# A change to a kernel

A Trainium2 kernel in raw Bass. Each change is traced through the code before it is run; then its result is given, and at the end why.

## The inputs

From the reference program:

~~~python
D_MODEL = 1024
BATCH = 1
SEQ = 512
DEPTH = 1
FOX_HEADS = 4
FOX_HEAD_DIM = D_MODEL // 16
RET_HEADS = 4
RET_HEAD_DIM = D_MODEL // 16
GDN_HEADS = 4
GDN_HEAD_DIM = D_MODEL // 8
FOX_WIDTH = FOX_HEADS * FOX_HEAD_DIM
RET_WIDTH = RET_HEADS * RET_HEAD_DIM
GDN_WIDTH = GDN_HEADS * GDN_HEAD_DIM
D_MIX = FOX_WIDTH + RET_WIDTH + GDN_WIDTH
Q_BLOCK = 128
RET_CHUNK = 128
GDN_CHUNK = 64
CONV_WIDTH = 4
RET_ANGLE_BASE = 10000.0
N_GROUPS = 4
EXPERTS_PER_GROUP = 8
TOP_K_EXPERTS = 2
EXPERT_FF = D_MODEL // 4
NORM_EPS = 1e-6
IN_SPLITS = (FOX_WIDTH, FOX_WIDTH, FOX_WIDTH, FOX_HEADS,
             RET_WIDTH, RET_WIDTH, RET_WIDTH, RET_WIDTH,
             GDN_WIDTH, GDN_WIDTH, GDN_WIDTH, GDN_WIDTH, GDN_HEADS, GDN_HEADS)
D_IN = sum(IN_SPLITS)
kernel_name = "hybrid_fox_retnet_gdn_hmoe"
F32 = jnp.float32
~~~

The reference program's inputs, by name, type and shape:

~~~text
x: float32 [1, 512, 1024]
norm1_w: float32 [1, 1024]
w_in: float32 [1, 1024, 3852]
fox_forget_bias: float32 [1, 4]
gdn_conv_w: float32 [1, 4, 1536]
gdn_a_log: float32 [1, 4]
gdn_dt_bias: float32 [1, 4]
gdn_norm_w: float32 [1, 128]
w_out: float32 [1, 1024, 1024]
norm2_w: float32 [1, 1024]
router_group_w: float32 [1, 1024, 4]
router_group_b: float32 [1, 4]
router_expert_w: float32 [1, 1024, 32]
router_expert_b: float32 [1, 4, 8]
expert_w1: float32 [1, 4, 8, 1024, 256]
expert_w3: float32 [1, 4, 8, 1024, 256]
expert_w2: float32 [1, 4, 8, 256, 1024]
final_norm_w: float32 [1024]
~~~

## The kernel

This version passes the check below. Parts that the changes do not touch are left out, as marked.

~~~python
from contextlib import ExitStack
import math
import numpy as np
import concourse.bass as bass
from concourse import mybir
F32 = mybir.dt.float32
F32R = mybir.dt.float32r
BF16 = mybir.dt.bfloat16
I32 = mybir.dt.int32
U32 = mybir.dt.uint32
ACT = mybir.ActivationFunctionType
ALU = mybir.AluOpType
AX_X = mybir.AxisListType.X
P = 128
D = 1024
S = 512
T = S // P
KC = D // P
HK = KC // 2
NH = 4
HD = 64
# ... lines 22 to 29 left out
TURNED = [u // 2 % 2 for u in range(PAIRS)]
HALVES = [(u + PAIRS, u) if TURNED[u] else (u, u + PAIRS) for u in range(PAIRS)]
# ... lines 32 to 38 stand in the diff
WMAX = 260
GROUPS = [("n", "zb", GZ + 260, 260), ("n", "fv", FV, 260),
# ... lines 41 to 44 left out
GIDX = {g[1]: i for i, g in enumerate(GROUPS)}
NIN = len(GROUPS)
GR_IN = 2 * NIN
# ... lines 48 to 56 left out
for _g, (_n, _i, _parts, _, _, _, _kind) in enumerate(GRANULES):
    _at += _i < _parts - 1
    PART_DONE[_g] = _at if _i < _parts - 1 else ("y", _n, (2 if _n == NIN else T - 1) if _kind == "n" else 1)
# ... lines 60 to 66 stand in the diff
AFTER[14].append(("ss", 0))
AFTER[15] += [("ssT", 0), ("dec", 0), ("dec", 1)]
AFTER[16] += [("ss", 1), ("kt", 0), ("kt", 1), ("ssT", 1), ("kt", 2), ("ktv", 0), ("ktv", 1), ("ktv", 2), ("decx", 0)]
# ... lines 70 to 80 left out
TILES = (0, 1, 3, 2)
LAST_ROUND = (3, 0, 1, 2)
FOX = [(0, t) for t in range(T)] + [(1, t) for t in TILES]
NFOX = len(FOX)
KSTEPS = NFOX + 2
WS = {1: 1, 3: 2, 5: 3}
OO = {0: 0, 2: 1, 4: 2, 6: 3}
RS = {0: (0, 0), 1: (0, 2), 3: (2, 0), 4: (2, 2)}
RO = {2: 0, 5: 1}
RT = {3: 0, 6: 1}
MT = [4, 5, 6, 7, 2, 3]
PW = [S - j * P for j in range(T)]
POFF = [sum(PW[:j]) for j in range(T)]
def tensor_orders():
    a, b = [], []
    for g in range(GR_IN):
# ... lines 97 to 99 left out
        for task in AFTER[g]:
# ... lines 101 to 112 left out
            elif task[0] == "lv":
                _, pr, lv = task
# ... lines 115 to 150 left out
BANK = {}
# ... lines 152 to 157 left out
        BANK[_name] = (_base + _b, _uses[_b])
# ... lines 159 to 164 left out
CONST = {}
# ... lines 166 to 171 left out
NCONST = _at
RING = 4096
NSTAY = CONST["tri"][0]
# ... lines 175 to 216 left out
def build(nc, consts, x, turned, lead, w_in, foxb, alog, dtb, gnw, w_out, n2w, rgw, rgb, rew, reb,
          ew1, ew3, ew2, fnw, out):
    KB = 1024
    BASE = RING + 128
    C0 = 1056
    R1 = 29 * KB
    R2 = R1 + 32 * KB
    RM = R2 + 29 * KB
    R7 = RM + 16 * KB
    R8 = R7 + 12 * KB
    R9 = R8 + 12 * KB
    R5 = R9 + 20 * KB
    R4 = R5 + 8 * KB
    R3 = R4 + 20 * KB
    with ExitStack() as ctx:
        def at(name, shape, offset, dt=F32):
            return nc.alloc_sbuf_tensor_at(name, shape, dt, offset=BASE + offset)
        def sem(name):
            return ctx.enter_context(nc.semaphore(name))
        arena = ctx.enter_context(nc.sbuf_tensor("arena", [P, (229344 - BASE) // 4 - 16], F32))
        CT = at("CT", [P, NCONST], C0)
# ... lines 238 to 255 left out
        PRB = at("PRB", [P, NG + NE], q0 + 128)
# ... lines 257 to 263 stand in the diff
        hHi = at("hHi", [P, KC, S], R1, F32R)
        hLo = at("hLo", [P, KC, S], R1 + 16 * KB, F32R)
        gsz = HK * WMAX * 4
# ... lines 267 to 279 left out
        X0 = at("X0", [P, T, D], RM)
# ... lines 281 to 284 left out
        oret = at("oret", [P, T, 256], R7)
        osq = at("osq", [P, T, 256], R7 + 4 * KB)
        fqT = at("fqT", [P, 2, S], R8)
        fkT = at("fkT", [P, 2, S], R8 + 4 * KB)
# ... lines 289 to 292 left out
        xt0 = at("xt0", [P, KC, S], R3 + 16 * KB)
        cacc = [at(f"cacc{i}", [P, S], R9 + (8 + 2 * i) * KB) for i in range(2)]
# ... lines 295 to 298 left out
        FX = [R9 + (8 + 2 * i) * KB for i in range(6)] + [R1 + (20 + 2 * i) * KB for i in range(6)]
# ... lines 300 to 305 stand in the diff
            return [at(f"{name}{i}", [P, NH, P], R4 + (slot * 2 + i) * 2 * KB) for i in range(2)]
        Nm, Xm, Um, Ym, Dm = (pair(n, i) for i, n in enumerate(("Nm", "Xm", "Um", "Ym", "Dm")))
# ... lines 308 to 318 left out
        St = at("St", [P, NH, P], R4 + 18 * KB)
# ... lines 320 to 322 left out
        kbg = at("kbg", [P, T, NH, P], R3 + 24 * KB)
        ktail = at("ktail", [P, T, NH, P], R3 + 32 * KB)
        gsq = [at(f"gsq{t}", [P, NH, P], R3 + (8 + 2 * t) * KB) for t in range(T)]
# ... lines 326 to 328 left out
        ssx, rx = keep[:, 0:4], keep[:, 4:8]
        egl = keep[:, 8:24]
        mx, nmx, rs, ri = keep[:, 24:40], keep[:, 40:56], keep[:, 56:72], keep[:, 72:88]
# ... lines 332 to 344 left out
        ssk, ssq, rks, br, bgr, etr = (sml(512 + 16 * i, 16) for i in range(6))
# ... lines 346 to 356 stand in the diff
        cum_done = sem("cum_done"); rows_done = sem("rows_done"); cexp_done = sem("cexp_done")
        vb_done = sem("vb_done"); s_bw = sem("s_bw"); s_cB = sem("s_cB"); s_gB = [sem(f"s_gB{t}") for t in range(T)]; xe_done = sem("xe_done")
        sq_done = sem("sq_done"); root_done = sem("root_done"); ss_read = sem("ss_read"); kt_done = sem("kt_done")
        d_raw = sem("d_raw"); d_exp = sem("d_exp"); og_done = sem("og_done"); or_done = sem("or_done"); ds_ready = sem("ds_ready")
        di_ready = sem("di_ready"); qg_ready = sem("qg_ready")
# ... lines 362 to 368 stand in the diff
        def psum(name):
            return pb[BANK[name][0]]
        TIGHT, LATE = GR_IN - 5, GR_IN + 4
# ... lines 372 to 390 left out
        def wait_full(e, name):
            b, n = BANK[name]
            e.wait_ge(full[b], n + 1)
        def wait_read(e, name):
            b, n = BANK[name]
            e.wait_ge(free[b], n + 1)
        def release(ins, name):
            return ins.then_inc(free[BANK[name][0]], 1)
        tcol = {"v0": 8, "v1": 10, "k0": 4, "k1": 6, "q0": 0, "q1": 2}
        CONVN = {"v0": 0, "v1": 2, "k0": 4, "k1": 6, "q0": 8, "q1": 10}
# ... lines 401 to 438 left out
        zt = at("zt", [P, D], R3 + 32 * KB)
# ... lines 440 to 453 left out
        yd = nc.dram_tensor("yd", [2 * S, D], F32, kind="Internal")
# ... lines 455 to 469 left out
        s_zero = sem("s_zero"); zero_set = sem("zero_set"); gw_ready = sem("gw_ready"); tok_ready = sem("tok_ready"); rows_half = sem("rows_half"); first_half = sem("first_half"); w3_half = sem("w3_half"); fn_full = sem("fn_full"); w1_half = sem("w1_half")
# ... lines 471 to 473 left out
        acc_done = sem("acc_done")
        ssf_done = sem("ssf_done"); fin_done = sem("fin_done")
        def third(p, u):
            return p * (6 if u % 3 == 0 else 5) + u // 3
        def passes(e, unit, start):
# ... lines 479 to 481 left out
            with e.Fori(0, n) as p:
                for u in range(PAIRS):
                    unit(p, u)
                e.sem_inc(pass_done, 1)
# ... lines 486 to 490 left out
        block = ctx.enter_context(nc.Block())
# ... lines 492 to 506 stand in the diff
                             src[chunks[0] * P:(chunks[-1] + 1) * P, c0:c0 + w].rearrange("(c p) n -> p c n", p=P)
                             ).then_inc(raw_full[g % 3], 16)
            granule(0)
# ... lines 510 to 515 left out
            tokens(1)
# ... lines 517 to 524 stand in the diff
                             (PRB[:, 0:NG], rgb[0:1, :].broadcast_to([P, NG])),
# ... lines 526 to 531 stand in the diff
                sp.dma_start(cbd.ap()[1], rowsG).then_inc(s_bw, 16)
            def keys_in():
                for h in range(NH):
                    sp.dma_start(cB8[:, h, :].rearrange("p (t n) -> p t n", t=T),
                                 cbd.ap()[0:1].rearrange("o (t h) p -> o h t p", h=NH)[:, h].broadcast_to([P, T, P])
                                 ).then_inc(s_cB, 16)
            def rows_in(t):
# ... lines 539 to 545 stand in the diff
                if g == 13:
# ... lines 547 to 549 left out
                if 13 <= g < 13 + T:
# ... lines 551 to 558 stand in the diff
                sp.dma_start(w1[u % 4][:, :, :].rearrange("p a n -> p (a n)"), ew1[u]).then_inc(w1_full[u % 4], 16)
# ... lines 560 to 563 left out
            sp.wait_ge(scores_read, 1)
            load_w3(3)
            wait_full(sp, ("rB", 1))
# ... lines 567 to 569 left out
            sp.wait_ge(gsq_read, 1)
            residual(2)
            residual(3)
            wait_full(sp, ("fO", NFOX - 1))
# ... lines 574 to 615 left out
            with sp.Fori(0, n) as p:
                for u in range(PAIRS - 3):
                    U = p * PAIRS + u
# ... lines 619 to 644 left out
            for t in range(T):
                sp.dma_start(yt[t][:, :, :], yd.ap().rearrange("(k t p) d -> t p k d", k=2, p=P)[t]).then_inc(s_y[t], 16)
# ... lines 647 to 653 left out
        def _(pe):
            order = {0: list(ORDER_A), 1: list(ORDER_B)}
            def begin(name):
                b, n = BANK[name]
                assert order[b // 4].pop(0) == name, name
                if n:
                    pe.wait_ge(free[b], n)
                return pb[b]
            def end(ins, name):
# ... lines 663 to 670 stand in the diff
                    name = ("y", n, b)
                    if ready is not None:
                        ready(b)
                    ps = begin(name) if at == 0 else psum(name)
                    for c, kc in enumerate(chunks):
# ... lines 676 to 683 stand in the diff
                            terms = ((hi[:, c, ch], hHi[:, kc, :]), (hi[:, c, ch], hLo[:, kc, :]),
                                     (lo[:, c, ch], hHi[:, kc, :]))
                        for i, (l, r) in enumerate(terms):
                            m = pe.matmul(o, l, r, start=(at == 0 and c == 0 and i == 0),
                                          stop=(at == parts - 1 and kc == chunks[-1] and i == 2), skip_group_check=True)
                    if at == parts - 1:
                        end(m, name)
                    if at < parts - 1 and b == (tiles[-1] if kind == "n" else 1):
                        m.then_inc(half_used, 1)
                    if between is not None:
                        between(b)
            def first_granule():
                n, _, _, chunks, _, w, _ = GRANULES[0]
                hi, lo = high_of(0), low_of(0)
                tiles = [begin(("y", n, b)) for b in range(T)]
                pe.wait_ge(first_low, 1)
                for c, kc in enumerate(chunks):
                    pe.wait_ge(xlo_done, kc + 1)
                    if c == HK // 2:
# ... lines 703 to 710 stand in the diff
                ps = begin(name)
# ... lines 712 to 721 left out
            def mm(o, l, r):
# ... lines 723 to 730 stand in the diff
                    pe.wait_ge(silu_done, h + 1)
                    four(k, lambda t, o: pe.transpose(o, vS[h % 2][:, t * P:(t + 1) * P], ident))
                elif k[0] == "gcum":
                    pe.wait_ge(gates_done, 1)
                    ps = begin(k)
                    mm(ps[:, 0:16], tri, gg)
                    mm(ps[:, 16:32], ones, gg)
                    pe.matmul(ps[:, 32:48], tri, lf, start=True, stop=False)
# ... lines 739 to 754 left out
                elif k[0] == "prep":
                    t = k[1]
                    tk = slice(t * P, (t + 1) * P)
# ... lines 758 to 765 left out
                elif k[0] == "lv":
                    _, pr, lv = k
# ... lines 768 to 797 left out
            for g in range(GR_IN):
# ... lines 799 to 802 left out
                for k in AFTER[g]:
                    task(k)
            for i in range(4):
# ... lines 806 to 815 stand in the diff
                    w = (t + 1) * P
                    two = [begin(("fS", k, i)) for i in range(2)]
# ... lines 818 to 822 left out
                if k in WS:
                    n = WS[k]
                    wait_read(pe, ("Sp", n - 1))
# ... lines 826 to 851 left out
                if k in RO:
                    pr = RO[k]
# ... lines 854 to 864 left out
                if k in RT:
                    pr = RT[k]
                    wait_read(pe, ("rO", pr))
                    four(("rB", pr), lambda t, o: pe.transpose(o, oretT[pr][:, t * P:(t + 1) * P], ident))
                if 1 <= k <= NFOX:
                    pr, t = FOX[k - 1]
                    for i in range(2):
                        name = ("fT", k - 1, i)
                        pe.wait_ge(pf_ready, 2 * k - 1 + i)
# ... lines 874 to 877 left out
                if k >= 2:
                    pr, t = FOX[k - 2]
# ... lines 880 to 889 left out
            for k in range(NFOX):
                step(k)
            def attention_tile(b):
# ... lines 893 to 899 stand in the diff
                        pe.wait_ge(mixr_done, 1)
# ... lines 901 to 1091 left out
        def weight_high(e, g):
# ... lines 1093 to 1099 left out
            e.activation(high_of(g), raw_of(g), ACT.Copy).then_inc(whi_done, 1)
        @block.scalar
        def _(act):
# ... lines 1103 to 1106 left out
                act.wait_ge(act_self, cnt[0])
            act.dma_start(lead_in[:, :], lead).then_inc(s_lead, 16)
# ... lines 1109 to 1118 stand in the diff
            for c in range(HK):
                high_part(c)
            weight_high(act, 1)
            for c in range(HK, KC):
                high_part(c)
# ... lines 1124 to 1132 stand in the diff
                    for t in range(T):
# ... lines 1134 to 1140 stand in the diff
                        elif what == "zb":
                            cp(mix[:, t, GW + 260:D], ps[:, 0:252])
                            i = cp(GAB[:, t, :], ps[:, 252:260])
                        elif what == "za":
                            i = cp(mix[:, t, GW:GW + 260], ps[:, 0:260])
                        elif what == "rg":
                            i = cp(mix[:, t, 256:GW], ps[:, 0:256])
                        else:
                            i = cp({"rq": rq, "rk": rk, "rv": rv}[what][:, t, :], ps[:, 0:256])
# ... lines 1150 to 1168 stand in the diff
                            if h >= 2:
                                act.wait_ge(vb_done, h - 1)
                        else:
                            dst = (kT if what[0] == "k" else qT)[:, h, :]
                        act.activation(dst, cacc[i % 2][:, :], ACT.Silu).then_inc(silu_done, 1)
                        if b == 0 and what != "q1":
                            weight_high(act, 2 * n + 4)
                        if what[0] != "v":
                            act.wait_ge(silu_done, i + 1)
                            act.activation(nrm[i - 4][:, :], dst, ACT.Square).then_inc(sq_done, 1)
            def task(k):
                if k[0] == "evac":
                    evac(k[1])
                elif k[0] == "gates":
# ... lines 1183 to 1185 left out
                    act.activation(ea, PAL[:, :], ACT.Exp).then_inc(gexp_done, 1)
# ... lines 1187 to 1226 left out
            def decay_rows(t0):
                for t in (t0, t0 + 1):
                    act.activation(gB[t], gB[t], ACT.Exp).then_inc(xe_done, 1)
            for g in range(GR_IN):
# ... lines 1231 to 1234 left out
                for k in AFTER[g]:
                    task(k)
                    if k == ("fin", 0):
# ... lines 1238 to 1243 stand in the diff
                name = ("rT", i)
                wait_full(act, name)
                release(act.activation((rqT if i < 2 else rkT)[:, i % 2, :], psum(name)[:, :], ACT.Copy), name)
            for k in range(KSTEPS):
                if k < NFOX:
                    pr, t = FOX[k]
# ... lines 1250 to 1259 stand in the diff
                    name = ("o", n)
                    wait_full(act, name)
                    j = act.activation(kbg[:, n, :, :], psum(name)[:, :].rearrange("p (h n) -> p h n", h=NH), ACT.Copy)
# ... lines 1263 to 1272 left out
                if 1 <= k <= NFOX:
                    pr, t = FOX[k - 1]
                    for i in range(2):
                        name = ("fT", k - 1, i)
                        wait_full(act, name)
                        if k >= 3:
                            wait_full(act, ("fO", k - 3))
# ... lines 1280 to 1284 left out
                if k == KSTEPS - 1:
                    act.wait_ge(ssr_done, 1)
                    act.activation(ssn, ssn, ACT.Sqrt, scale=1.0 / P, bias=eps).then_inc(rtr_done, 1)
                    act.wait_ge(ssr_done, 2)
                    act.activation(ssx4, ssx4, ACT.Sqrt, scale=1.0 / HD, bias=eps).then_inc(rtr_done, 1)
                if k >= 2:
# ... lines 1291 to 1301 stand in the diff
            def squares_and_columns(n):
                for t in range(T):
                    wait_read(act, ("y", NIN + n, t))
                    for j in range(OUTB[n][0] // 256, sum(OUTB[n]) // 256):
                        link(act.activation(sqj[:, :], x2[:, t, j * 256:(j + 1) * 256], ACT.Square,
                                            accum_out=ssp[:, 4 * t + j:4 * t + j + 1]))
# ... lines 1308 to 1311 left out
                if n == NOUT - 1:
                    act.sem_inc(ssp_done, 1)
# ... lines 1314 to 1331 left out
            def turned(U):
# ... lines 1333 to 1358 left out
        def _(pool):
# ... lines 1360 to 1374 left out
            def task(k):
                if k[0] == "prep":
                    t = k[1]
                    i = t % 2
                    tk = slice(t * P, (t + 1) * P)
# ... lines 1380 to 1423 left out
            j.then_inc(zg_done, 1)
# ... lines 1425 to 1442 stand in the diff
                if g == GR_IN + 2:
                    pool.wait_ge(s_rw, 48)
                    pool.tensor_tensor(rw[:, :, :], rw[:, :, :], n2p[:, :].unsqueeze(2).broadcast_to([P, KC, NG + NE]),
# ... lines 1446 to 1450 left out
            def gather(U, s, ready=2):
                pool.wait_ge(idx_ready, U + ready)
                pool.sem_inc(pool_step, 1)
# ... lines 1454 to 1456 left out
            def scatter(U, o):
                pool.wait_ge(oyA, U + 2)
                pool.wait_ge(oyB, U + 2)
                pool.sem_inc(pool_step, 1)
# ... lines 1461 to 1483 left out
        def _(dve):
# ... lines 1485 to 1489 left out
            def v4(name):
                return psum(name)[:, :].rearrange("p (h n) -> p h n", h=NH)
            dve.memset(zt[:, :], 0.0).then_inc(zero_set, 1)
# ... lines 1493 to 1496 left out
            for one_ahead in (idx_full, idx_ready, xt_full, xt_ready, xt_ready, gate_full, sa_ready, up_full, hid_ready, ht_full, ht_ready, oyA, oyB):
                dve.sem_inc(one_ahead, 1)
            dve.wait_ge(whi_done, 1)
            hc = slice(0, HK // 2)
            dve.tensor_tensor(low_of(0)[:, hc, :], raw_of(0)[:, hc, :], high_of(0)[:, hc, :].bitcast(F32),
# ... lines 1502 to 1542 stand in the diff
                dve.wait_ge(s_par, 16 * 6)
                dtv = PDT[:, :].unsqueeze(1).broadcast_to([P, T, 4])
# ... lines 1545 to 1569 left out
                dve.tensor_tensor(lfc[:, 12:16], lfc[:, 8:12], lf[:, 8:12], ALU.add).then_inc(gates_done, 1)
# ... lines 1571 to 1580 stand in the diff
                    wait_full(dve, k)
                    dve.tensor_copy(cum, psum(k)[:, 0:48]).then_inc(cum_done, 1)
                    dve.tensor_copy(rowsG, psum(k)[0:16, 64:192])
                    dve.tensor_scalar(rowsF, psum(k)[0:16, 192:320], -float(HD ** 0.5), None, ALU.mult).then_inc(rows_done, 1)
                    dve.wait_ge(cum_done, 1)
                    release(dve.tensor_tensor(tl, cum[:, 16:32], cum[:, 0:16], ALU.subtract), k)
                    dve.wait_ge(free[BANK[k][0]], BANK[k][1] + 1)
                    dve.sem_inc(cum_done, 1)
                    dve.wait_ge(cexp_done, 1)
                    link(dve.tensor_tensor(bgc, beta, egc, ALU.mult))
                elif k[0] == "vt":
# ... lines 1592 to 1596 left out
                    dve.wait_ge(free[BANK[k][0]], BANK[k][1] + 1)
                    dve.sem_inc(vb_done, 1)
# ... lines 1599 to 1662 left out
                elif k[0] == "lv":
                    _, pr, lv = k
# ... lines 1665 to 1683 left out
            def gate_step(i):
                m = mix[:, :, GW + i * 2 * P:GW + (i + 1) * 2 * P].rearrange("p t (h n) -> p t h n", h=2)
                norm = rn.rearrange("p (t h) -> p t h", t=T)[:, :, 2 * i:2 * i + 2]
                dve.tensor_tensor(m, m, norm.unsqueeze(3).broadcast_to([P, T, 2, P]), ALU.mult).then_inc(mixg_done, 2)
# ... lines 1688 to 1693 left out
            for k in range(KSTEPS):
                if k == min(WS):
                    state_sum(WS[k])
                if k < NFOX:
                    pr, t = FOX[k]
                    w = (t + 1) * P
                    for i in range(2):
# ... lines 1701 to 1705 left out
                            dve.wait_ge(rot_done, 2)
# ... lines 1707 to 1717 stand in the diff
                    n = OO[k]
                    name = ("Sp", n)
                    wait_full(dve, name)
# ... lines 1721 to 1731 stand in the diff
                    for jj in (j0, j0 + 1):
# ... lines 1733 to 1739 left out
                    if k == max(RS):
                        wait_read(dve, name)
                        dve.sem_inc(scores_read, 1)
                if k in SQUARES:
                    t = SQUARES.index(k)
                    dve.wait_ge(sqr_done, t + 1)
                    j = dve.tensor_reduce(ssn[:, 4 * t:4 * t + 4], gsq[t][:, :, :], AX_X, ALU.add)
                    if t == T - 1:
                        j.then_inc(gsq_read, 1)
                if k < NFOX:
                    pr, t = FOX[k]
                    w = (t + 1) * P
                    for i in range(2):
                        u = 2 * k + i
                        dve.wait_ge(pe_ready, u + 1)
                        link(dve.reciprocal(ri[:, u:u + 1], rs[:, u:u + 1]))
                        f = Pf[k % 2][i][:, 0:w]
                        dve.tensor_scalar(f, f, ri[:, u:u + 1], None, ALU.mult).then_inc(pf_ready, 1)
# ... lines 1758 to 1760 left out
                if k == KSTEPS - 2:
                    dve.wait_ge(sqr_done, T + 1)
                    dve.tensor_reduce(ssx4.rearrange("p (t h) -> p t h", t=T),
                                      osq[:, :, :].rearrange("p t (h n) -> p t h n", h=NH), AX_X, ALU.add).then_inc(ssr_done, 1)
                if k == KSTEPS - 1:
                    dve.wait_ge(rtr_done, 1)
                    link(dve.reciprocal(rn, ssn))
# ... lines 1768 to 1795 stand in the diff
            dve.wait_ge(s_x2, 16 * T)
# ... lines 1797 to 1803 left out
            dve.sem_inc(slots_freed, 2)
# ... lines 1805 to 1813 left out
            dve.reciprocal(r2, ss2).then_inc(r2_done, 1)
# ... lines 1815 to 1917 left out
            def turned(U):
# ... lines 1919 to 1999 left out
def kernel(**inputs):
# ... lines 2001 to 2007 left out
    args = [nc.dram_tensor("const_dram", table.shape, _mybir.dt.from_np(table.dtype), kind="ExternalInput").ap()]
# ... lines 2009 to 2011 left out
    for name in _INS:
# ... lines 2013 to 2019 left out
        args.append(nc.dram_tensor(f"in_{name}_dram", a.shape, _mybir.dt.from_np(a.dtype), kind="ExternalInput").ap())
    for i, (shape, dtype) in enumerate(_OUTS):
        dt = _mybir.dt.from_np(_np.dtype(dtype))
        args.append(nc.dram_tensor(f"out_{i}_dram", shape, dt, kind="ExternalOutput").ap())
# ... lines 2024 to 2026 left out
~~~

## The check

Each version is built for the chip and then run in the instruction-level simulator with its race detector on. The run must end, and the outputs must be finite and agree with the reference within bounds. A version can fail by a data race, a semaphore race, a deadlock, NaN or inf, wrong values, a read of memory that it has not written, or a refusal by the build. The simulator fills memory that was never written with NaN and refuses most reads of bytes that still belong to an earlier tile.

## Change 1, to the kernel above

~~~diff
--- before.py
+++ after.py
@@ -32,7 +32,7 @@
 NEG = -1e30
 LEVELS = 6
 HB = P // 2
-WARM = 36
+WARM = 30
 FQ, FK, FV, FFG = 0, 256, 512, 768
 RQ, RK, RV, RG = 772, 1028, 1284, 1540
 GQ, GK, GV, GZ, GA, GB = 1796, 2308, 2820, 3332, 3844, 3848
@@ -60,7 +60,8 @@
 AFTER = {g: [] for g in range(GR_IN)}
 for _i in range(NIN):
     AFTER[2 * _i + 1].append(("evac", _i))
-AFTER[3] += [("gates",), ("rb",)]
+AFTER[1].append(("rb",))
+AFTER[3].append(("gates",))
 AFTER[5].append(("gcum",))
 AFTER[7][:0] = [("vt", 0), ("vt", 1)]
 AFTER[9][:0] = [("vt", 2), ("vt", 3)]
@@ -257,7 +258,8 @@
         PGN = at("PGN", [P, P], q0 + 480)
         assert q0 + 480 + 512 <= C0
         RB = at("RB", [P, S], 16 * KB)
-        yr = [at(f"yr{i}", [P, S], (18 + 2 * i) * KB) for i in range(2)]
+        hHi0 = at("hHi0", [P, KC, S], R7, F32R)
+        hLo0 = at("hLo0", [P, KC, S], R5, F32R)
         lead_in = at("lead_in", [P, KC + 4 * 12], 22 * KB)
         n1p, PCW = lead_in[:, 0:KC], lead_in[:, KC:].rearrange("p (k b) -> p k b", k=4)
         assert C0 + NCONST * 4 <= 16 * KB
@@ -300,6 +302,8 @@
         Sx = [[at(f"Sx{i}{j}", [P, S], FX[j + 2 * i]) for j in range(2)] for i in range(2)]
         Pf = [[at(f"Pf{i}{j}", [P, S], FX[6 + j + 2 * i]) for j in range(2)] for i in range(2)]
         PT = [[at(f"PT{i}{j}", [P, T, P], FX[(4 if i == 0 else 10) + j]) for j in range(2)] for i in range(2)]
+        foxF = at("foxF", [P, NFOX, P], R1 + 4 * KB)
+        Stg = at("Stg", [P, NH, P], R1 + 13 * KB)
         small = at("small", [P, 1024], R9 + 16 * KB)
         attnT = at("attnT", [P, T, NH, P], R5)
         def pair(name, slot):
@@ -346,11 +350,11 @@
         pb = [ctx.enter_context(nc.psum_tensor(f"bank{i}", [P, 512], F32)) for i in range(8)]
         full = [sem(f"full{i}") for i in range(8)]
         free = [sem(f"free{i}") for i in range(8)]
-        s_const = sem("s_const"); s_lead = sem("s_lead"); s_xt = [sem(f"s_xt{i}") for i in range(3)]; s_par = sem("s_par")
-        s_x = [sem(f"s_x{t}") for t in range(T)]
+        s_const = sem("s_const"); s_lead = sem("s_lead"); s_xt = [sem(f"s_xt{i}") for i in range(4)]; s_par = sem("s_par")
+        s_x = [sem(f"s_x{i}") for i in range(2)]
         raw_full = [sem(f"raw_full{i}") for i in range(3)]
         whi_done = sem("whi_done"); wlo_done = sem("wlo_done"); half_used = sem("half_used")
-        ssx_done = sem("ssx_done"); first_low = sem("first_low"); xlo_done = sem("xlo_done"); conv_step = sem("conv_step"); hhi_done = sem("hhi_done")
+        ssx_done = sem("ssx_done"); first_low = sem("first_low"); xlo_done = sem("xlo_done"); tok_scaled = sem("tok_scaled"); hhi_done = sem("hhi_done")
         act_self = sem("act_self"); dve_self = sem("dve_self"); pool_self = sem("pool_self")
         tap0_done = sem("tap0_done"); silu_done = sem("silu_done")
         z_in = sem("z_in"); gexp_in = sem("gexp_in"); gexp_done = sem("gexp_done"); gates_done = sem("gates_done")
@@ -362,7 +366,7 @@
         uinit = sem("uinit")
         y_copied = sem("y_copied")
         rot_done = sem("rot_done")
-        sx_ready = sem("sx_ready"); pe_ready = sem("pe_ready"); pf_ready = sem("pf_ready"); foxh_done = sem("foxh_done"); gsq_read = sem("gsq_read"); scores_read = sem("scores_read")
+        pe_ready = sem("pe_ready"); pf_ready = sem("pf_ready"); foxl_done = sem("foxl_done"); stg_ready = sem("stg_ready"); gsq_read = sem("gsq_read"); scores_read = sem("scores_read")
         zg_done = sem("zg_done"); sqr_done = sem("sqr_done"); ssr_done = sem("ssr_done"); rtr_done = sem("rtr_done")
         mixr_done = sem("mixr_done"); mixg_done = sem("mixg_done"); rk_done = sem("rk_done"); silu2_done = sem("silu2_done"); s_x2 = sem("s_x2in")
         s_out = sem("s_out")
@@ -492,15 +496,13 @@
         @block.sync
         def _(sp):
             def tokens(t):
-                sp.dma_start(X0[:, t, :], x[0, t * P:(t + 1) * P, :]).then_inc(s_x[t], 16)
+                sp.dma_start(X0[:, t, :], x[0, t * P:(t + 1) * P, :]).then_inc(s_x[t // 2], 16)
             def turned_tokens(i):
                 sp.dma_start(xt0[:, 2 * i:2 * i + 2, :].rearrange("p c n -> p (c n)"),
-                             turned[:, 2 * i * S:(2 * i + 2) * S]).then_inc(s_xt[min(i, 2)], 16)
+                             turned[:, 2 * i * S:(2 * i + 2) * S]).then_inc(s_xt[i], 16)
             def granule(g):
                 if g >= 3:
                     sp.wait_ge(wlo_done, g - 2)
-                if g == 3:
-                    sp.wait_ge(first_low, 1)
                 _, _, _, chunks, c0, w, _ = GRANULES[g]
                 src = w_in[0] if g < GR_IN else w_out[0]
                 sp.dma_start(raw_of(g),
@@ -517,8 +519,10 @@
             granule(2)
             tokens(2)
             tokens(3)
+            sp.wait_ge(first_low, 1)
+            granule(3)
             sp.dma_start(CT[:, 0:NSTAY], consts[:, 0:NSTAY]).then_inc(s_const, 16)
-            sp.dma_start(CT[:, NSTAY:], consts[:, NSTAY:]).then_inc(s_const, 16)
+            granule(4)
             for dst, src in ((PDT[:, :], dtb[0:1, :].broadcast_to([P, 4])),
                              (PAL[:, :], alog[0:1, :].broadcast_to([P, 4])),
                              (PFB[:, :], foxb[0:1, :].broadcast_to([P, 4])),
@@ -526,6 +530,7 @@
                              (PRB[:, NG:], reb.rearrange("a g e -> a (g e)").broadcast_to([P, NE])),
                              (PGN[:, :], gnw[0:1, :].broadcast_to([P, P]))):
                 sp.dma_start(dst, src).then_inc(s_par, 16)
+            sp.dma_start(CT[:, NSTAY:], consts[:, NSTAY:]).then_inc(s_const, 16)
             def rows_out():
                 sp.wait_ge(rows_done, 1)
                 sp.dma_start(cbd.ap()[0], rowsF).then_inc(s_bw, 16)
@@ -539,7 +544,7 @@
                 sp.dma_start(gB[t], cbd.ap()[1:2, NH * t:NH * (t + 1), :].rearrange("o (a b) n -> o a b n", a=2).broadcast_to([P, 2, 2, P])
                              ).then_inc(s_gB[t], 16)
             sp.wait_ge(zero_set, 1)
-            for g in range(3, GR_IN + 4):
+            for g in range(5, GR_IN + 4):
                 granule(g)
                 if g == 11:
                     rows_out()
@@ -551,8 +556,8 @@
                     rows_in(g - 13)
                 if g == 19:
                     keys_in()
-                if 4 <= g < 12:
-                    sp.dma_start(yd.ap().rearrange("(a p) d -> a p d", p=P)[g - 4], zt[:, :]).then_inc(s_zero, 16)
+                if 5 <= g < 13:
+                    sp.dma_start(yd.ap().rearrange("(a p) d -> a p d", p=P)[g - 5], zt[:, :]).then_inc(s_zero, 16)
             def residual(t):
                 sp.dma_start(x2[:, t, :], x[0, t * P:(t + 1) * P, :]).then_inc(s_x2, 16)
             def load_w1(u):
@@ -663,8 +668,9 @@
                 ins.then_inc(full[BANK[name][0]], 1)
             def granule(g, ready=None, between=None, tiles=range(T)):
                 pe.wait_ge(wlo_done, g + 1)
-                if g == 1:
-                    pe.wait_ge(xlo_done, KC)
+                if g in (1, 4, 5):
+                    pe.wait_ge(xlo_done, {1: KC, 4: KC + HK, 5: 2 * KC}[g])
+                H, L = (hHi0, hLo0) if g < 4 else (hHi, hLo)
                 n, at, parts, chunks, _, w, kind = GRANULES[g]
                 hi, lo = high_of(g), low_of(g)
                 for b in tiles if kind == "n" else range(2):
@@ -676,8 +682,8 @@
                         if kind == "n":
                             tk = slice(b * P, (b + 1) * P)
                             o = ps[:, 0:w]
-                            terms = ((hHi[:, kc, tk], hi[:, c, :]), (hHi[:, kc, tk], lo[:, c, :]),
-                                     (hLo[:, kc, tk], hi[:, c, :]))
+                            terms = ((H[:, kc, tk], hi[:, c, :]), (H[:, kc, tk], lo[:, c, :]),
+                                     (L[:, kc, tk], hi[:, c, :]))
                         else:
                             ch = slice(b * P, (b + 1) * P)
                             o = ps[:, :]
@@ -703,8 +709,8 @@
                         pe.wait_ge(wlo_done, 1)
                     for b in range(T):
                         tk = slice(b * P, (b + 1) * P)
-                        for i, (l, r) in enumerate(((hHi[:, kc, tk], hi[:, c, :]), (hHi[:, kc, tk], lo[:, c, :]),
-                                                    (hLo[:, kc, tk], hi[:, c, :]))):
+                        for i, (l, r) in enumerate(((hHi0[:, kc, tk], hi[:, c, :]), (hHi0[:, kc, tk], lo[:, c, :]),
+                                                    (hLo0[:, kc, tk], hi[:, c, :]))):
                             m = pe.matmul(tiles[b][:, 0:w], l, r, start=(c == 0 and i == 0), stop=False, skip_group_check=True)
                 m.then_inc(half_used, 1)
             def four(name, f):
@@ -723,8 +729,8 @@
                 return pe.matmul(o, l, r, start=True, stop=True)
             def task(k):
                 if k[0] == "rb":
-                    pe.wait_ge(s_const, 32)
-                    pe.wait_ge(ssx_done, 3)
+                    pe.wait_ge(s_const, 16)
+                    pe.wait_ge(ssx_done, 2)
                     four(k, lambda t, o: mm(o, rx[:, t:t + 1].broadcast_to([P, P]), ident))
                 elif k[0] == "vt":
                     h = k[1]
@@ -806,10 +812,7 @@
                 src = rq if i < 2 else rk
                 pe.wait_ge(rot_done, 1 if i < 2 else 2)
                 four(("rT", i), lambda t, o: pe.transpose(o, src[:, t, (i % 2) * P:(i % 2 + 1) * P], ident))
-            pe.wait_ge(y_copied, 4)
-            for n in (GIDX["fq"], GIDX["fk"]):
-                for b in range(2):
-                    wait_read(pe, ("y", n, b))
+            pe.wait_ge(y_copied, 6)
             def step(k):
                 if k < NFOX:
                     pr, t = FOX[k]
@@ -893,7 +896,7 @@
                 at = TILES.index(b)
                 if 1 <= at <= 2:
                     step(NFOX - 1 + at)
-                wait_read(pe, ("fO", T + at))
+                pe.wait_ge(foxl_done, T + at + 1)
             def turn_mixed(q):
                 for c in QUARTERS[q]:
                     if c == 2:
@@ -1109,10 +1112,13 @@
             act.wait_ge(one_set, 1)
             act.activation(rs[0:1, 0:1], rs[0:1, 0:1], ACT.Sqrt)
             def squares(t):
-                act.wait_ge(s_x[t], 16)
+                act.wait_ge(s_x[t // 2], 32)
                 link(act.activation(junk[:, :], X0[:, t, :], ACT.Square, accum_out=ssx[:, t:t + 1]))
             def high_part(c):
-                act.wait_ge(s_xt[min(c // 2, 2)], 16 if c < HK else 32)
+                act.wait_ge(s_xt[c // 2], 16)
+                act.activation(hHi0[:, c, :], xt0[:, c, :], ACT.Copy, scale=n1p[:, c:c + 1]).then_inc(hhi_done, 1)
+            def scaled_high(c):
+                act.wait_ge(tok_scaled, c + 1)
                 act.activation(hHi[:, c, :], xt0[:, c, :], ACT.Copy, scale=n1p[:, c:c + 1]).then_inc(hhi_done, 1)
             weight_high(act, 0)
             act.wait_ge(s_lead, 16)
@@ -1124,9 +1130,10 @@
             squares(0)
             squares(1)
             weight_high(act, 2)
-            act.wait_ge(ssx_done, 1)
+            squares(2)
+            squares(3)
             act.activation(ssx, ssx, ACT.Sqrt, scale=1.0 / D, bias=epsm[:, :]).then_inc(ssx_done, 1)
-            act.wait_ge(ssx_done, 3)
+            act.wait_ge(ssx_done, 2)
             def evac(n):
                 kind, what, _, w = GROUPS[n]
                 if kind == "n":
@@ -1134,7 +1141,7 @@
                         name = ("y", n, t)
                         wait_full(act, name)
                         ps = psum(name)
-                        cp = lambda dst, src: act.activation(dst, src, ACT.Copy, scale=rx[:, t:t + 1])
+                        cp = lambda dst, src: act.activation(dst, src, ACT.Copy, scale=rx[:, t:t + 1] if n < 2 else 1.0)
                         if what == "fv":
                             cp(fv[:, t, :], ps[:, 0:256])
                             i = cp(FFT[:, t, :], ps[:, 256:260])
@@ -1150,19 +1157,26 @@
                         release(i, name)
                     act.wait_ge(free[BANK[name][0]], BANK[name][1] + 1)
                     act.sem_inc(y_copied, 1) if what not in ("zb", "za", "rg") else act.sem_inc(z_in, 1)
-                elif what in CONVN:
+                elif what in ("fq", "fk"):
+                    for b in range(2):
+                        name = ("y", n, b)
+                        wait_full(act, name)
+                        release(act.activation((fqT if what == "fq" else fkT)[:, b, :], psum(name)[:, :], ACT.Copy), name)
+                    act.wait_ge(free[BANK[name][0]], BANK[name][1] + 1)
+                    act.sem_inc(y_copied, 1)
+                else:
                     for b in range(2):
                         name = ("y", n, b)
                         blk = tcol[what] + b
                         i = CONVN[what] + b
-                        act.wait_ge(conv_step, 2 * i + 1)
+                        wait_full(act, name)
                         if i >= 2:
                             act.wait_ge(silu_done, i - 1)
-                        act.activation(cacc[i % 2][:, :], yr[i % 2][:, :], ACT.Copy,
+                        act.activation(cacc[i % 2][:, :], psum(name)[:, :], ACT.Copy,
                                        scale=PCW[:, 3, blk:blk + 1]).then_inc(tap0_done, 1)
                     for b in range(2):
                         i = CONVN[what] + b
-                        act.wait_ge(conv_step, 2 * i + 2)
+                        wait_read(act, ("y", n, b))
                         h = i % 4
                         if what[0] == "v":
                             dst = vS[h % 2][:, :]
@@ -1238,6 +1252,9 @@
                         decay_rows(2)
                     if k in behind or plain and k[0] == "evac" and not behind:
                         weight_high(act, g + 2)
+                if g in (1, 2):
+                    for c in range((g - 1) * HK, g * HK):
+                        scaled_high(c)
                 if g == 16:
                     weight_high(act, 18)
             for i in range(4):
@@ -1250,10 +1267,10 @@
                     w = (t + 1) * P
                     for i in range(2):
                         u = 2 * k + i
-                        act.wait_ge(sx_ready, u + 1)
+                        wait_read(act, ("fS", k, i))
                         if k >= 2:
                             wait_full(act, ("fT", k - 2, i))
-                        act.activation(Pf[k % 2][i][:, 0:w], Sx[k % 2][i][:, 0:w], ACT.Exp, scale=HD ** -0.5,
+                        act.activation(Pf[k % 2][i][:, 0:w], Sx[k % 2][i][:, 0:w], ACT.Exp, scale=-1.0,
                                        bias=nmx[:, u:u + 1], accum_out=rs[:, u:u + 1]).then_inc(pe_ready, 1)
                 if k in OO:
                     n = OO[k]
@@ -1291,11 +1308,14 @@
                     pr, t = FOX[k - 2]
                     name = ("fO", k - 2)
                     wait_full(act, name)
-                    act.activation(hHi[:, pr, t * P:(t + 1) * P], psum(name)[:, 0:P], ACT.Copy).then_inc(foxh_done, 1)
+                    act.activation(hHi[:, pr, t * P:(t + 1) * P], psum(name)[:, 0:P], ACT.Copy)
+                    release(act.activation(foxF[:, k - 2, :], psum(name)[:, 0:P], ACT.Copy), name)
             for q, chunks in enumerate(QUARTERS[1:]):
                 for c in chunks:
                     name = ("mT", c)
                     wait_full(act, name)
+                    if c == 2:
+                        act.wait_ge(foxl_done, NFOX)
                     act.activation(hHi[:, c, :], psum(name)[:, :], ACT.Copy).then_inc(hhi_done, 1)
                 weight_high(act, GR_IN + 2 + q)
             weight_high(act, GR_IN + 5)
@@ -1425,18 +1445,34 @@
             def by_heads(t):
                 m4 = mix[:, t, GW:D].rearrange("p (h n) -> p h n", h=NH)
                 pool.tensor_tensor(m4, m4, kbg[:, t, :, :], ALU.mult).then_inc(og_done, 1)
-            for t in range(T):
-                wait_read(pool, ("o", t))
-                pool.tensor_tensor(gsq[t][:, :, :], kbg[:, t, :, :], kbg[:, t, :, :], ALU.mult).then_inc(sqr_done, 1)
-                if t == 0:
-                    pool.wait_ge(zg_done, 1)
-                if t < T - 1:
-                    by_heads(t)
-            for pr in range(NH // 2):
-                wait_read(pool, ("rB", pr))
-            pool.tensor_tensor(osq[:, :, :], oret[:, :, :], oret[:, :, :], ALU.mult).then_inc(sqr_done, 1)
-            pool.wait_ge(pf_ready, 2 * NFOX)
-            by_heads(T - 1)
+            def decayed_state(n):
+                wait_read(pool, ("Sp", n - 1))
+                decay = egl[:, 4 * n:4 * n + 4].unsqueeze(2).broadcast_to([P, NH, P])
+                pool.tensor_tensor(Stg[:, :, :], St[:, :, :], decay, ALU.mult).then_inc(stg_ready, 1)
+            for k in range(KSTEPS):
+                if k in OO:
+                    t = OO[k]
+                    if 1 <= t < T - 1:
+                        decayed_state(t)
+                    wait_read(pool, ("o", t))
+                    pool.tensor_tensor(gsq[t][:, :, :], kbg[:, t, :, :], kbg[:, t, :, :], ALU.mult).then_inc(sqr_done, 1)
+                    if t == 0:
+                        pool.wait_ge(zg_done, 1)
+                    if t < T - 1:
+                        by_heads(t)
+                if k == max(RT):
+                    for pr in range(NH // 2):
+                        wait_read(pool, ("rB", pr))
+                    pool.tensor_tensor(osq[:, :, :], oret[:, :, :], oret[:, :, :], ALU.mult).then_inc(sqr_done, 1)
+                if k >= 2:
+                    pr, t = FOX[k - 2]
+                    tk = slice(t * P, (t + 1) * P)
+                    wait_read(pool, ("fO", k - 2))
+                    pool.tensor_tensor(hLo[:, pr, tk], foxF[:, k - 2, :], hHi[:, pr, tk].bitcast(F32),
+                                       ALU.subtract).then_inc(foxl_done, 1)
+                if k == NFOX - 1:
+                    pool.wait_ge(pf_ready, 2 * NFOX)
+                    by_heads(T - 1)
             pool.tensor_tensor(mix[:, :, 256:GW], mix[:, :, 256:GW], oret[:, :, :], ALU.mult).then_inc(or_done, 1)
             for g in range(GR_IN, GR - 2):
                 weight_low(g + 2)
@@ -1502,41 +1538,38 @@
                               ALU.subtract).then_inc(first_low, 1)
             for c in range(KC):
                 dve.wait_ge(hhi_done, c + 1)
+                dve.scalar_tensor_tensor(out=hLo0[:, c, :], in0=xt0[:, c, :], scalar=n1p[:, c:c + 1],
+                                         in1=hHi0[:, c, :].bitcast(F32), op0=ALU.mult, op1=ALU.subtract).then_inc(xlo_done, 1)
+            dve.wait_ge(ssx_done, 1)
+            dve.reciprocal(rx, ssx).then_inc(ssx_done, 1)
+            name = ("rb",)
+            wait_full(dve, name)
+            release(dve.tensor_copy(RB[:, :], psum(name)[:, :]), name)
+            wait_read(dve, name)
+            dve.wait_ge(xlo_done, KC)
+            for c in range(KC):
+                dve.tensor_tensor(xt0[:, c, :], xt0[:, c, :], RB[:, :], ALU.mult).then_inc(tok_scaled, 1)
+            for c in range(KC):
+                dve.wait_ge(hhi_done, KC + c + 1)
                 dve.scalar_tensor_tensor(out=hLo[:, c, :], in0=xt0[:, c, :], scalar=n1p[:, c:c + 1],
                                          in1=hHi[:, c, :].bitcast(F32), op0=ALU.mult, op1=ALU.subtract).then_inc(xlo_done, 1)
-            for t in (2, 3):
-                dve.wait_ge(s_x[t], 16)
-                j = dve.tensor_tensor_reduce(out=X0[:, t, :], in0=X0[:, t, :], in1=X0[:, t, :], scale=1.0, scalar=0.0,
-                                             op0=ALU.mult, op1=ALU.add, accum_out=ssx[:, t:t + 1])
-            j.then_inc(ssx_done, 1)
-            dve.wait_ge(ssx_done, 2)
-            dve.reciprocal(rx, ssx).then_inc(ssx_done, 1)
             def evac(n):
                 kind, what, _, _ = GROUPS[n]
-                if what in ("fq", "fk"):
-                    for b in range(2):
-                        name = ("y", n, b)
-                        wait_full(dve, name)
-                        release(dve.tensor_tensor((fqT if what == "fq" else fkT)[:, b, :], psum(name)[:, :], RB[:, :], ALU.mult), name)
                 if what not in CONVN:
                     return
                 for b in range(2):
                     name = ("y", n, b)
                     i = CONVN[what] + b
                     blk = tcol[what] + b
-                    wait_full(dve, name)
-                    release(dve.tensor_tensor(yr[i % 2][:, :], psum(name)[:, :], RB[:, :], ALU.mult), name)
-                    wait_read(dve, name)
-                    dve.sem_inc(conv_step, 1)
                     dve.wait_ge(tap0_done, i + 1)
                     a = cacc[i % 2]
                     for s in (1, 2, 3):
-                        j = dve.scalar_tensor_tensor(out=a[:, s:S], in0=yr[i % 2][:, 0:S - s],
+                        j = dve.scalar_tensor_tensor(out=a[:, s:S], in0=psum(name)[:, 0:S - s],
                                                      scalar=PCW[:, 3 - s, blk:blk + 1], in1=a[:, s:S],
                                                      op0=ALU.mult, op1=ALU.add)
                         if s < 3:
                             link(j)
-                    j.then_inc(conv_step, 1)
+                    release(j, name)
             def gates():
                 dve.wait_ge(y_copied, 1)
                 dve.wait_ge(z_in, 1)
@@ -1571,10 +1604,6 @@
             def task(k):
                 if k[0] == "evac":
                     evac(k[1])
-                elif k[0] == "rb":
-                    wait_full(dve, k)
-                    release(dve.tensor_copy(RB[:, :], psum(k)[:, :]), k)
-                    wait_read(dve, k)
                 elif k[0] == "gates":
                     gates()
                 elif k[0] == "gcum":
@@ -1707,11 +1736,9 @@
                         if k >= 2:
                             dve.wait_ge(pe_ready, u - 3)
                         j = dve.tensor_tensor_reduce(out=Sx[k % 2][i][:, 0:w], in0=psum(name)[:, 0:w], in1=cB8[:, 2 * pr + i, 0:w],
-                                                     scale=1.0, scalar=-3.0e38, op0=ALU.add, op1=ALU.max,
-                                                     accum_out=mx[:, u:u + 1])
+                                                     scale=-float(HD ** -0.5), scalar=3.0e38, op0=ALU.add, op1=ALU.min,
+                                                     accum_out=nmx[:, u:u + 1])
                         release(j, name)
-                        dve.wait_ge(free[BANK[name][0]], BANK[name][1] + 1)
-                        dve.tensor_scalar(nmx[:, u:u + 1], mx[:, u:u + 1], -float(HD ** -0.5), None, ALU.mult).then_inc(sx_ready, 1)
                 if k in WS and k > min(WS):
                     state_sum(WS[k])
                 if k in OO and OO[k] < T - 1:
@@ -1721,11 +1748,8 @@
                     if n == 0:
                         j = dve.tensor_copy(St[:, :, :], v4(name))
                     else:
-                        for h in range(NH):
-                            j = dve.scalar_tensor_tensor(out=St[:, h, :], in0=St[:, h, :],
-                                                         scalar=egl[:, 4 * n + h:4 * n + h + 1],
-                                                         in1=psum(name)[:, h * P:(h + 1) * P],
-                                                         op0=ALU.mult, op1=ALU.add)
+                        dve.wait_ge(stg_ready, n)
+                        j = dve.tensor_tensor(St[:, :, :], v4(name), Stg[:, :, :], ALU.add)
                     release(j, name)
                 if k in RS:
                     n0, j0 = RS[k]
@@ -1768,28 +1792,24 @@
                     link(dve.tensor_tensor(rn, rn, rqs[:, :], ALU.mult))
                     dve.wait_ge(og_done, T)
                     gate_step(0)
-                if k >= 2:
-                    pr, t = FOX[k - 2]
-                    name = ("fO", k - 2)
-                    dve.wait_ge(foxh_done, k - 1)
-                    tk = slice(t * P, (t + 1) * P)
-                    release(dve.tensor_tensor(hLo[:, pr, tk], psum(name)[:, 0:P], hHi[:, pr, tk].bitcast(F32), ALU.subtract), name)
             def retention_step():
                 m = mix[:, :, 256:GW].rearrange("p t (h n) -> p t h n", h=NH)
                 norm = ssx4.rearrange("p (t h) -> p t h", t=T)
                 dve.tensor_tensor(m, m, norm.unsqueeze(3).broadcast_to([P, T, NH, HD]), ALU.mult).then_inc(mixr_done, 1)
             def low_part(c):
                 name = ("mT", c)
-                dve.wait_ge(hhi_done, 2 * T + MT.index(c) + 1)
+                dve.wait_ge(hhi_done, 2 * KC + MT.index(c) + 1)
                 release(dve.tensor_tensor(hLo[:, c, :], psum(name)[:, :], hHi[:, c, :].bitcast(F32), ALU.subtract), name)
             gate_step(1)
             dve.wait_ge(mixg_done, NH)
             dve.sem_inc(slots_freed, 1)
             dve.wait_ge(rtr_done, 2)
             link(dve.reciprocal(ssx4, ssx4))
+            for c in MT[:2]:
+                low_part(c)
             dve.wait_ge(or_done, 1)
             retention_step()
-            for c in MT:
+            for c in MT[2:]:
                 low_part(c)
             dve.tensor_copy(rankb[:, :], const("rankm"))
             dve.tensor_copy(onesb[:, :], ones)
~~~

### Trace

1. Hunks in order.
- `WARM` goes from 36 to 30.
- `("rb",)` moves from `AFTER[3]` to `AFTER[1]`.
- `yr` goes; `hHi0` appears at R7 and `hLo0` at R5.
- `foxF` is placed at R1+4K and `Stg` at R1+13K.
- Semaphores: `s_xt` becomes four, `s_x` becomes two; `tok_scaled`, `foxl_done`, `stg_ready` are new; `conv_step`, `sx_ready`, `foxh_done` go.
- SP loads are reordered, and the second constants load moves behind granule 4 and the parameters.
- PE: operands H, L are chosen by granule; rb waits `s_const` 16 instead of 32; `y_copied` 6; `foxl_done`.
- ACT: all four squares, scaled highs, the fq/fk evacuation, convolution taps from PSUM, Exp with scale -1, `foxF`.
- Pool: one k loop with decayed state and fox low parts.
- DVE: token scaling, convolution from PSUM, negated score reduction, state addition.

2. Space of the new names. R7 is 106K, R8 118K, R5 150K, R4 158K. `hHi0` is 8*512*4 = 16K, so 106K to 122K, over `oret`, `osq` and `fqT`. `hLo0` is 150K to 166K, over `attnT` and the first 8K of R4. Can an evacuation overwrite them while granules 0 to 3 read? `fqT` is written after its own group is full, and matmuls complete in program order, so granules 0 to 3 are finished by then. The addresses of `fv`, `FFT`, `GAB` and `mix` are left out, so that part stays unjudged.

3. Two-phase activations. DVE makes `hLo0` for c = 0..7 after `hhi_done` 1..8, taking `xlo_done` to 8. It then waits `ssx_done` 1, posts 2, copies RB and scales `xt0`. ACT reads for `hHi0` precede `hhi_done` 8, which DVE has seen. ACT `scaled_high(c)` waits `tok_scaled` c+1, and DVE low parts wait `hhi_done` 9..16. PE needs 8 at granule 1, 12 at granule 4 (`KC + HK`) and 16 at granule 5. The first trip needs chunk 0 at 9, the last chunk 7 at 16. `low_part` now starts at `2 * KC + ... + 1` = 17, which agrees.

4. Does this chain close on itself? PE finishes granule 1, then rb needs `ssx_done` 2. ACT posts 1 after the four squares, DVE posts 2 without a wait of its own on PE. ACT evacuates group 0 and only then waits for scaled tokens. DVE waits rb full, which PE supplies after granule 1. No cycle is visible. The scale `rx[:, t:t + 1] if n < 2 else 1.0` matches granules 0 to 3 being unscaled.

5. Token semaphores. `s_x[t // 2]` receives two loads and ACT waits 32, their total. Each `s_xt[i]` receives one load and is waited at 16. Neither wait can be met by a part of the loads sharing it.

6. The constants. SP issues `CT[:, 0:NSTAY]` with `.then_inc(s_const, 16)`, then `granule(4)`, six parameter loads, and `CT[:, NSTAY:]`, also `.then_inc(s_const, 16)`. PE rb used to wait 32, the total; now it has `pe.wait_ge(s_const, 16)`. What keeps the second load's increments out until PE has passed? Between the issues stands only `wlo_done` 2 inside granule 4. That value is also needed by PE for granule 1, before rb, so it does not order the second load behind the PE wait. Nor does SP wait for the first constants load to land.

7. Could the shared SP queue supply the order? The Trainium skill's DMA page says completion is not FIFO per issuing engine and that two DMAs in flight on one semaphore let increments of the later one fill the count of the earlier. So 16 can be made up partly or wholly from the second load while `ident` has not landed. The wait can be met by different increments. This is a concrete failure of the semaphore race kind.

8. The removed total has a second duty. `NSTAY = CONST["tri"][0]`, so `tri` comes in the second load. PE gcum prints `pe.wait_ge(gates_done, 1)` and then reads `tri`. Whether DVE or another engine waited 32 before is in left-out lines; if not, this is a data race as well. It stays a secondary suspicion.

9. Convolution. ACT waits the bank full, writes `cacc` and posts `tap0_done`; DVE waits i+1, then reads the same bank and adds taps 1, 2, 3, linked. For i=0 and i=1 ACT works in the second bank while DVE is in the first. ACT waits `wait_read` before Silu and `silu_done` i-1 before reusing `cacc`. One PSUM input per DVE instruction is legal.

10. `y_copied`: fv, rq, rk, rv give 4, and fq and fk now give 2 more, so 6 is reachable. Intermediate waits for rotation and the group order are left out; no finding there.

11. Fox scores. Taking the scale as applied before the reduction, `Sx` holds -(s+b)/8, its minimum is the negative maximum in `nmx`, and Exp gives exp((s+b)/8 - max). ACT waits the release carried by that very instruction. `Sx` reuse waits `pe_ready` u-3: for u=4 that is 1, the Exp of u=0.

12. State. Pool at k=2 waits Sp 0 read, writes `Stg` and posts 1; DVE n=1 waits 1, so the overwrite of `St` follows Pool's read. At k=4 Pool waits Sp 1 read before rewriting `Stg`, and DVE n=2 waits 2. n=3 is skipped on both sides.

13. Fox parts. `foxF` is 8*128*4 = 4K, over `hHi` chunks 2 and 3. ACT's second copy carries the release, Pool posts `foxl_done`, PE asks for T+at+1, from 5 to 8. ACT holds chunk 2 with `act.wait_ge(foxl_done, NFOX)`, and chunk 3 follows it. `Stg` lies in chunks 6 and 7; its last read precedes Sp 2's release, which PE awaits at k=5, before any mT. Pool at k=6 waits rB 1, produced at PE k=6, and by_heads(3) waits `pf_ready` 16 at k=7; neither needs a later Pool post.

14. Weighing: arithmetic, counts and the new aliases hold where printed. The one clear defect is the PE wait for 16 on `s_const` with two unordered loads incrementing it, reached early, after granule 1. A possible `tri` data race ranks below it. The forecast is a semaphore race; the doubt is whether the detector treats same-queue loads as ordered.

Verdict before the run: it fails with a semaphore race (chance of passing: 30 in 100).

### Result

The version failed with a semaphore race.

~~~text
SemaphoreRace: PE (I-667) waits for semaphore $116 s_const >= 16, which can be met by SP (I-216) (incremented it to 16) and also by SP (I-225) (incremented it to 32): on hardware the wait may pass after either.
~~~

## Trying a fix

Step 6 found this fault: PE's `s_const >= 16` can be met by the load at I-216 or I-225. PE needs the total, 32. That also covers `tri`, step 8's suspicion, and earlier transitive users; ordering the loads on SP alone would not.

~~~diff
--- before.py
+++ after.py
@@ -730,5 +730,5 @@
             def task(k):
                 if k[0] == "rb":
-                    pe.wait_ge(s_const, 16)
+                    pe.wait_ge(s_const, 32)
                     pe.wait_ge(ssx_done, 2)
                     four(k, lambda t, o: mm(o, rx[:, t:t + 1].broadcast_to([P, P]), ident))
~~~

Only all increments of both loads reach 32, so neither can stand in for the other. The new risk is a cycle: PE now also waits for granule 4's gate, `wlo_done` 2, but granule 1 already required that value before `rb`. The parameter loads need no compute event. The remaining doubt is a second fault hidden by the first, likely in intermediate `y_copied` counts or in the new aliases, whose other users are left out. Chance of passing: 77 in 100.

The patched version passed the check.

The run confirms that the total of 32 clears the race report and that no cycle follows; the patched version was not run on a chip. The patch cures the fault but adds more order than `rb` needs if `ident` lies in the first load: it gives up `rb` starting before the second load lands. A narrower repair would give each load its own semaphore, and would need a wait for the second load before gcum reads `tri`, unless left-out lines already give one. Making SP wait for the first load to land before it issues the second would also remove the semaphore race, but would not by itself order the `tri` read. The "earlier transitive users" are a guess at left-out lines.

## Why change 1 failed

The deciding rule is in the Trainium skill's DMA page: completion is not FIFO per issuing engine, and when two DMAs in flight share a semaphore, early increments of the later can fill the count of the earlier. A chip could therefore run rb on constants that have not landed (not run). Before the change PE waited for the total of both loads, which no mixture of their increments can reach early.

The trace in hindsight. Steps 6 and 7 decided it and hold, except for the word "wholly" in step 7. Both loads cover 128 partitions and so use the same 16 DMA engines, and each engine's increment lands only after that engine's earlier writes. Sixteen increments of the second load alone would therefore mean that the first had landed. A mixture of both loads' increments is what lets the wait pass early. The result settles the doubt in step 14: the detector does not take the increments of these two same-queue loads on one semaphore as ordered. Step 8's `tri` race rested on left-out lines and stays open for the failing version. The patched version does not have it, because PE passes the wait for the total in `rb`, in `AFTER[1]`, before gcum, in `AFTER[5]`. Step 7 took `ident` to lie in the first load, though its offset is left out. Steps 2 and 10 also left unprinted parts unjudged; the passing run reports no fault in them.

To carry over. When a wait on a semaphore shared by several loads asks for less than their total, check that each load it does not count is ordered after the wait, or after the increments that the wait counts. Either is enough; order of issue on the queue gives neither.
